# A change to a kernel

A Trainium2 kernel in Tile. Each change is traced through the code before it is run; then its result is given, and at the end why.

## The inputs

From the reference program:

~~~python
D_MODEL = 1024
BATCH = 1
SEQ = 256
DEPTH = 1
MLA_HEADS = 8
MLA_NOPE = 64
MLA_ROPE = 32
MLA_QK = MLA_NOPE + MLA_ROPE
MLA_V = 64
MLA_W = MLA_HEADS * MLA_V
MLA_Q_RANK = 256
MLA_KV_RANK = 128
ROPE_THETA = 10000.0
Q_BLOCK = 128
RWKV_HEADS = 8
RWKV_N = 64
RWKV_W = RWKV_HEADS * RWKV_N
DECAY_LORA = 64
AAA_LORA = 64
GATE_LORA = 128
MIX_W = MLA_W + RWKV_W
MLA_IN = MLA_Q_RANK + MLA_KV_RANK + MLA_ROPE
RWKV_IN = 3 * RWKV_W + DECAY_LORA + AAA_LORA + GATE_LORA
IN_W = MLA_IN + RWKV_IN
N_GROUPS = 4
EXPERTS_PER_GROUP = 8
N_EXPERTS = N_GROUPS * EXPERTS_PER_GROUP
TOP_K = 2
D_EXPERT = 256
NORM_EPS = 1e-6
LNX_EPS = 64e-5
DEPTH_2 = 2
D_PLE = 256
D_POOL = 512
D_CONV = D_MODEL - D_POOL
POOL_WINDOWS = (2, 4, 8, 16)
N_POOL_GROUPS = len(POOL_WINDOWS)
POOL_GROUP_DIM = D_POOL // N_POOL_GROUPS
CONV_WIDTH = 31
D_IN_PROJ = D_POOL + 2 * D_CONV
D_FF_DENSE = 2816
N_EXPERTS_2 = 8
D_FF_EXPERT = 3584
N_DENSE = (DEPTH_2 + 1) // 2
N_MOE = DEPTH_2 // 2
LN_EPS = 1e-5
def setup_inputs(seed=0):
    out = dict(first_inputs(seed))
    for name, value in second_inputs(seed + 1).items():
        if name != "x":
            out[name + "_2"] = value
    return out
def setup_inputs(seed=0):
    import zlib
    import numpy as np
    out = dict(_drawn_inputs(seed))
    spreads = {}
    factors = {'g_cq': 39.512,
     'rw_k_k': 44.671,
     'rw_k_a': 3.895,
     'rw_lnx_g': 7.944,
     'rw_lnx_b': 34.814,
     'b_group': 39.959,
     'b_expert': 22.173,
     'pool_scale_2': 5.848,
     'conv_b_2': 6.229,
     'conv_ln_g_2': 21.887,
     'conv_ln_b_2': 24.998,
     'g_kn': 16.512,
     'g_ckv': 3.293,
     'g_qn': 3.153,
     'g_mla_out': 6.902,
     'g_ffn': 4.526}
    for name, (base, spread) in spreads.items():
        noise = np.random.default_rng([zlib.crc32(name.encode()), seed]).standard_normal(out[name].shape)
        drawn = base * np.exp(spread * noise) if base else spread * noise
        out[name] = __import__('jax').numpy.asarray(drawn.astype(out[name].dtype))
    for name, factor in factors.items():
        out[name] = (out[name] * factor).astype(out[name].dtype)
    return out
~~~

## The kernel

This version passes the check below. Parts that the changes do not touch are left out, as marked.

~~~python
import math
from contextlib import ExitStack
import concourse.bass as bass
import concourse.tile as tile
from concourse import mybir
from concourse.masks import make_identity
F32 = mybir.dt.float32
F32R = mybir.dt.float32r
I32 = mybir.dt.int32
U32 = mybir.dt.uint32
AF = mybir.ActivationFunctionType
ALU = mybir.AluOpType
AX = mybir.AxisListType
PSUM = bass.MemoryType.PSUM
ADD, SUB, MUL = ALU.add, ALU.subtract, ALU.mult
MAX, MIN, EQ = ALU.max, ALU.min, ALU.is_equal
P = 128
D = 1024
KC = D // P
NT = 2
TOK = 256
NEG = -1.0e30
INV_FREQ = [10000.0 ** (-i / 16.0) for i in range(16)]
# ... lines 24 to 26 left out
TWO_PI_INV = 1.0 / (2.0 * math.pi)
class Kern:
    def __init__(self, nc, tc, ctx):
        self.nc, self.tc, self.ctx = nc, tc, ctx
        self.n = 0
        self.const = ctx.enter_context(tc.tile_pool(name="const", bufs=1))
    def nm(self, s):
        self.n += 1
        return f"{s}_{self.n}"
    def psum(self, ctx, bufs=8, name="ps"):
        return ctx.enter_context(self.tc.tile_pool(name=name, bufs=bufs, space=PSUM))
    def ps(self, pool=None):
        return (pool or self.ps_pool).tile([P, 512], F32, tag="ps", name=self.nm("ps"))
    def t(self, pool, shape, dt=F32, tag=None, bufs=None):
        n = self.nm(tag or "t")
        if tag is None:
            tag = n
        kw = {} if bufs is None else {"bufs": bufs}
        return pool.tile(list(shape), dt, tag=tag, name=n, **kw)
    def c(self, shape, dt=F32):
        return self.t(self.const, shape, dt)
    def base_consts(self):
        nc = self.nc
        self.one = self.c([P, 1])
        nc.vector.memset(self.one, 1.0)
        self.ident = self.c([P, P])
        make_identity(nc, self.ident)
        self.ones = self.c([P, P])
        nc.gpsimd.memset(self.ones, 1.0)
        self.upper = self.c([P, P])
        nc.gpsimd.memset(self.upper, 1.0)
        nc.gpsimd.affine_select(out=self.upper, in_=self.upper, pattern=[[1, P]], compare_op=ALU.is_gt,
                                fill=0.0, base=0, channel_multiplier=-1)
    def stream_pools(self, ctx, raw=6, split=3, side="left"):
        tc = self.tc
        self.raw = ctx.enter_context(tc.tile_pool(name="raw", bufs=raw, reuse_waits="tile", side=side))
        self.spl = ctx.enter_context(tc.tile_pool(name="spl", bufs=split, reuse_waits="tile", side=side))
    def load(self, src, kc, n):
        r = self.t(self.raw, [P, kc, n], F32, tag="raw")
        self.nc.sync.dma_start(r, src.rearrange("(k p) n -> p k n", p=P))
        return r
# ... lines 68 to 80 left out
    def mm3(self, out, a, b, first, last):
        mm = self.nc.tensor.matmul
        mm(out, a[0], b[0], start=first, stop=False)
        mm(out, a[0], b[1], start=False, stop=False)
        mm(out, a[1], b[0], start=False, stop=last)
    def warm(self, func, after=None):
        src = self.one if after is None else after
        o = self.c([P, 1])
        self.nc.scalar.activation(o, src, func, scale=0.0, bias=self.one)
# ... lines 90 to 112 left out
    def rstd(self, pool, ss, n, eps, shape=None):
        nc = self.nc
        v = self.t(pool, list(ss.shape), F32, tag="rstd", bufs=4)
        nc.vector.tensor_scalar(v, ss, 1.0 / n, eps, op0=MUL, op1=ADD)
        nc.vector.reciprocal(v, v)
        nc.scalar.activation(v, v, AF.Sqrt)
        return v
    def transpose_rows(self, rows, hi, lo, col=None, bias=None, full=None):
        nc = self.nc
        for c in range(KC):
# ... lines 123 to 133 left out
def mixer1(K, a, x, late, beside):
    nc, tc = K.nc, K.tc
    with ExitStack() as ctx:
        def open_pool(name, bufs=1, side="left"):
            cx = ctx.enter_context(ExitStack())
            p_ = cx.enter_context(tc.tile_pool(name=name, bufs=bufs, reuse_waits="tile", side=side))
            return cx, p_
# ... lines 141 to 144 left out
        tmpA = ctxA.enter_context(tc.tile_pool(name="m1At", bufs=2, reuse_waits="tile"))
        K.stream_pools(ctxA, 4, 3)
        K.ps_pool = K.psum(ctxA)
        T = lambda shape, dt=F32: K.t(pool, shape, dt)
        L = lambda shape, dt=F32: K.t(poolL, shape, dt)
        A = lambda shape, dt=F32: K.t(poolA, shape, dt)
        W = lambda shape, tag, dt=F32, bufs=None: K.t(tmp, shape, dt, tag=tag, bufs=bufs)
        WB = lambda shape, tag, dt=F32, bufs=None: K.t(tmpB, shape, dt, tag=tag, bufs=bufs)
        WC = lambda shape, tag, dt=F32, bufs=None: K.t(tmpC, shape, dt, tag=tag, bufs=bufs)
        WA = lambda shape, tag, dt=F32, bufs=None: K.t(tmpA, shape, dt, tag=tag, bufs=bufs)
# ... lines 155 to 170 left out
        K.transpose_rows(xr, hT[0], hT[1], col=cols["g_mix"])
# ... lines 172 to 210 left out
        pick = T([P, P])
# ... lines 212 to 236 left out
        def feats(col0, width, each):
            for m in range(width // P):
                if m % 2 == 0:
                    w = K.split(early[0] if col0 == 1952 else w_in(col0 + m * P))
                ps = K.ps()
                for c in range(KC):
                    K.mm3(ps[:, :TOK], tuple(z[:, c, (m % 2) * P:(m % 2 + 1) * P] for z in w),
                          tuple(z[:, c, :] for z in hT), c == 0, c == KC - 1)
                each(m, ps[:, :TOK])
        def shifted(dst, ps, f):
            nc.scalar.activation(dst, ps, AF.Copy, scale=omu[:, f:f + 1])
            nc.vector.scalar_tensor_tensor(dst[:, 1:], ps[:, :TOK - 1], cols["mu"][:, f:f + 1], dst[:, 1:],
                                           op0=MUL, op1=ADD)
# ... lines 250 to 262 left out
        sg = A([P, NT, 512])
# ... lines 264 to 280 left out
        SC = -math.exp(-0.5)
# ... lines 282 to 299 left out
        nc.scalar.activation(gam, gam, AF.Exp, scale=SC)
        X = L([P, 4, NT, 6, 64])
        BK = L([P, 4, NT, 4, 64])
        sl = lambda z, c, i, j: z[:, c, :, i:j + 1:j - i, :] if j - i > 1 else z[:, c, :, i:j + 1, :]
        nat = lambda z: z.rearrange("p (t j s) -> p t j s", t=2, j=2)
        rr = A([P, 4, TOK])
        def r_each(m, ps):
            shifted(rr[:, m, :], ps, m)
            nc.vector.tensor_tensor(sl(X, m, 0, 1), nat(rr[:, m, :]), nat(ei[:, m, :]), op=MUL)
# ... lines 309 to 311 left out
        def k_each(m, ps):
            shifted(kr[:, m, :], ps, 4 + m)
            nc.scalar.activation(kk[:, m, :], kr[:, m, :], AF.Copy, scale=cols["k_k"][:, m:m + 1])
            sq = WA([P, TOK], "sq")
            nc.scalar.activation(sq, kk[:, m, :], AF.Square)
            nc.tensor.matmul(kn[32 * m:32 * m + 32, :TOK], bo[:, 48:80], sq, start=True, stop=True)
            ka = WA([P, TOK], "ka")
            nc.vector.tensor_scalar(ka, ag[:, m, :], cols["k_a"][:, m:m + 1], oka[:, m:m + 1], op0=MUL, op1=ADD)
            nc.vector.tensor_tensor(kr[:, m, :], kr[:, m, :], ka, op=MUL)
            nc.vector.tensor_tensor(sl(BK, m, 1, 2), nat(kr[:, m, :]), nat(ev[:, m, :]), op=MUL)
        feats(928, 512, k_each)
        def v_each(m, ps):
            f = 8 + m
            for t in range(NT):
                dst = X[:, m, t, 4:6, :].rearrange("p j s -> p (j s)")
                nc.scalar.activation(dst, ps[:, t * P:(t + 1) * P], AF.Copy, scale=omu[:, f:f + 1])
                lo_ = 1 - t
                nc.vector.scalar_tensor_tensor(dst[:, lo_:], ps[:, t * P + lo_ - 1:t * P + P - 1],
                                               cols["mu"][:, f:f + 1], dst[:, lo_:], op0=MUL, op1=ADD)
# ... lines 331 to 354 left out
        K.ps_pool = K.psum(ctx, 4, "ps1")
        ps_mla = K.psum(ctx, 4, "ps2")
        ctxC, poolC = open_pool("m1C")
        tmpC = ctxC.enter_context(tc.tile_pool(name="m1Ct", bufs=2, reuse_waits="tile"))
# ... lines 359 to 382 left out
        nc.scalar.activation(cos, ang, AF.Sin, scale=0.5)
# ... lines 384 to 406 left out
        SCALE = 96 ** -0.5
# ... lines 408 to 498 left out
        tmpB = ctxB.enter_context(tc.tile_pool(name="m1Bt", bufs=2, reuse_waits="tile", side="right"))
        hf = lambda j: slice(64 * j, 64 * j + 64)
        HG, GR = [], []
# ... lines 502 to 520 left out
        def level(u, lev):
            o = WB([P, 4, P], "Hl", bufs=6)
            nc.gpsimd.tensor_tensor(o, HG[u[0]][:, 4 * u[1]:4 * u[1] + 4, :],
                                    lmask[:, lev, :].unsqueeze(1).to_broadcast([P, 4, P]), op=MUL)
            return o
        def each4(lhs, rhs, n=P):
            ps = K.ps()
            for h in range(4):
                nc.tensor.matmul(ps[:, h * n:(h + 1) * n], lhs[:, h, :], rhs(h), start=True, stop=True)
            return ps[:, :4 * n].rearrange("p (h s) -> p h s", h=4)
# ... lines 531 to 552 left out
        UV = [K.t(poolB, [P, 512]) for _ in range(4)]
        BKr = []
        TPT = K.t(poolB, [P, 4, 4, 64])
        Uv = [K.t(poolB, [P, 8, 64]) for _ in range(NT)]
        for t in range(NT):
# ... lines 558 to 569 left out
            VV = WB([P, 512], "Hl", bufs=6)
# ... lines 571 to 589 left out
        S = None
        for c in range(4):
# ... lines 592 to 630 left out
            if c < 3:
                S = S2
# ... lines 633 to 637 left out
        late_pool = lambda name, bufs: late.enter_context(tc.tile_pool(name=name, bufs=bufs, reuse_waits="tile", side="right"))
        poolD, tmpD = late_pool("m1D", 1), late_pool("m1Dt", 2)
        K.stream_pools(late, 2, 2, "right")
        WD = lambda shape, tag, dt=F32, bufs=None: K.t(tmpD, shape, dt, tag=tag, bufs=bufs)
# ... lines 642 to 672 left out
        for m in range(4):
# ... lines 674 to 678 left out
            nc.vector.scalar_tensor_tensor(cat[1][:, m, :], ps[:, :TOK], gcol, cat[0][:, m, :], op0=MUL, op1=SUB)
    def finish():
        for nh in range(2):
            ps = [K.ps() for _ in range(NT)]
            for h in range(2):
                w = ahead[h] if nh == 0 else w_o(nh, h)
                for t in range(NT):
                    for c in range(4):
                        cc = 4 * h + c
                        K.mm3(ps[t], tuple(z[:, cc, t * P:(t + 1) * P] for z in cat),
                              tuple(z[:, c, :] for z in w), cc == 0, cc == KC - 1)
            for t in range(NT):
                o = x[:, t, nh * 512:(nh + 1) * 512]
                nc.vector.tensor_tensor(o, ps[t], o, op=ADD)
    return finish
def iota_row(K, pool, n, base=0, dt=F32):
    nc = K.nc
    it = K.t(pool, [P, n], I32, tag=f"ioti{n}", bufs=1)
    nc.gpsimd.iota(it, pattern=[[1, n]], base=base, channel_multiplier=0)
    o = K.t(pool, [P, n], F32, tag=f"iotf{n}", bufs=1)
    nc.gpsimd.tensor_copy(o, it)
    return o
def top2(K, pool, vals, iota, n, scale=None):
    nc = K.nc
    W = lambda shape, tag, dt=F32: K.t(pool, shape, dt, tag=tag, bufs=2)
# ... lines 704 to 713 left out
        nc.vector.tensor_tensor(w1, w1, scale, op=MUL)
    nc.vector.tensor_tensor(w2, w1, d, op=MUL)
    return f8, w1, w2
def moe1_small(K, a, pool):
    nc = K.nc
    T = lambda shape: K.t(pool, shape)
    E = 32
# ... lines 721 to 729 left out
def moe1(K, a, x, wpool, small, cap=32):
    nc, tc = K.nc, K.tc
    E, F = 32, 256
    with ExitStack() as ctx:
        def open_pool(name, bufs=1):
            return ctx.enter_context(tc.tile_pool(name=name, bufs=bufs, reuse_waits="tile", side="right"))
        pool, tmp, more = open_pool("e1"), open_pool("e1t", 2), open_pool("e1w")
        T = lambda shape, dt=F32: K.t(pool, shape, dt)
        W = lambda shape, tag, dt=F32, bufs=None: K.t(tmp, shape, dt, tag=tag, bufs=bufs)
        wr, br, gp = small
        iota = iota_row(K, pool, 32)
        slots = iota
# ... lines 742 to 766 left out
        ps = K.ps()
# ... lines 768 to 776 left out
        A, comb, slot, over = T([P, NT, E]), T([P, NT, E]), T([P, NT, E]), T([P, NT, E])
# ... lines 778 to 812 left out
        ps = K.ps()
# ... lines 814 to 828 left out
        acc = [K.ps() for _ in range(4)]
        xg = None
        for g in range(8):
            if g % 2 == 0:
                xg = W([P, KC, 256], "xg")
                for k in range(KC):
# ... lines 835 to 841 left out
                    if k % 2:
                        nc.scalar.activation(xg[:, k, :], ps[:, :256], AF.Copy, scale=gp[:, k:k + 1])
                    else:
                        nc.vector.tensor_scalar(xg[:, k, :], ps[:, :256], gp[:, k:k + 1], None, op0=MUL)
            wg, wd = [], []
            for e in range(4 * g, 4 * g + 4):
                w = K.t(more if e % 6 == 5 else wpool, [P, 2, KC, F], F32, tag="gu")
                nc.sync.dma_start(w[:, 0], a["w_gate"][0, e].rearrange("(p k) f -> p k f", k=KC))
                nc.sync.dma_start(w[:, 1], a["w_up"][0, e].rearrange("(p k) f -> p k f", k=KC))
# ... lines 851 to 857 left out
            for k in range(KC):
                for e in range(4):
                    nc.tensor.matmul(ps[32 * e:32 * e + 32, :], xg[:, k, o + 32 * e:o + 32 * e + 32], wg[e][:, :, k, :],
                                     start=(k == 0), stop=(k == KC - 1))
            sg = W([P, F], "sg", bufs=1)
            nc.scalar.activation(sg, ps[:, :F], AF.Silu)
            hid = W([P, F], "hid")
            nc.vector.tensor_tensor(hid.rearrange("q (k p) -> q p k", k=2), sg.rearrange("q (p k) -> q p k", k=2),
                                    ps[:, F:].rearrange("q (p k) -> q p k", k=2), op=MUL)
            pt = K.ps()
            for k in range(2):
                nc.tensor.transpose(pt[:, k * P:(k + 1) * P], hid[:, k * P:(k + 1) * P], K.ident)
            hT = W([P, 2, P], "hT")
            nc.scalar.activation(hT, pt[:, :256].rearrange("p (k s) -> p k s", k=2), AF.Copy)
            pt = K.ps()
            for t in range(NT):
                nc.tensor.transpose(pt[:, t * P:(t + 1) * P], hotf[:, t, g * P:(g + 1) * P], K.ident)
            hotT = W([P, TOK], "hotT", F32R)
            nc.vector.tensor_copy(hotT, pt[:, :TOK])
            if g == 0:
                cw = T([P, 8])
                ps = K.ps()
                for q in range(8):
                    for t in range(NT):
                        nc.tensor.matmul(ps[:, q * 4:q * 4 + 4], hotf[:, t, q * P:(q + 1) * P], comb[:, t, 4 * q:4 * q + 4],
                                         start=(t == 0), stop=(t == 1))
                for e in range(4):
# ... lines 885 to 887 left out
            for h in range(2):
                ps = K.ps()
                hs = slice(h * 512, (h + 1) * 512)
                for k in range(2):
                    for e in range(4):
                        nc.tensor.matmul(ps[32 * e:32 * e + 32, :], hT[:, k, 32 * e:32 * e + 32], wd[e][:, k, hs],
                                         start=(k == 0), stop=(k == 1))
                nc.scalar.activation(dh[0][:, hs], ps, AF.Copy, scale=cw[:, g:g + 1])
                nc.vector.scalar_tensor_tensor(dh[1][:, hs], ps, cw[:, g:g + 1], dh[0][:, hs], op0=MUL, op1=SUB)
                for t in range(NT):
                    for z in dh:
                        nc.tensor.matmul(acc[2 * t + h], hotT[:, t * P:(t + 1) * P], z[:, hs],
                                         start=(g == 0 and z is dh[0]), stop=(g == 7 and z is dh[1]))
        for t in range(NT):
            for h in range(2):
                o = x[:, t, h * 512:(h + 1) * 512]
                nc.vector.tensor_tensor(o, acc[2 * t + h], o, op=ADD)
        ps = K.ps()
        for t in range(NT):
            nc.tensor.matmul(ps[:, :E], K.ones, A[:, t, :], start=(t == 0), stop=(t == 1))
        most, mosti = T([P, 1]), T([P, 1], I32)
        nc.vector.tensor_reduce(most, ps[:, :E], axis=AX.X, op=MAX)
        nc.vector.tensor_copy(mosti, most)
        n = nc.values_load(mosti[0:1, 0:1], min_val=0, max_val=TOK)
        with tc.If(n > cap):
            tT = W([P, KC, TOK], "xg")
            for k in range(KC):
                ps = K.ps()
                for t in range(NT):
                    for i in range(2):
                        nc.tensor.matmul(ps[:, t * P:(t + 1) * P], xn[i].bitcast(F32)[:, t, k * P:(k + 1) * P], K.ident,
                                         start=(i == 0), stop=(i == 1))
                nc.vector.tensor_scalar(tT[:, k, :], ps[:, :TOK], gp[:, k:k + 1], None, op0=MUL)
            with tc.For_i(0, E, 1) as e:
                w = K.t(wpool, [P, 2, KC, F], F32, tag="gu")
                nc.sync.dma_start(w[:, 0], a["w_gate"][0, bass.ds(e, 1)].rearrange("e (p k) f -> p (e k) f", k=KC))
                nc.sync.dma_start(w[:, 1], a["w_up"][0, bass.ds(e, 1)].rearrange("e (p k) f -> p (e k) f", k=KC))
                v = K.t(wpool, [P, 2, D], F32, tag="dn")
                nc.sync.dma_start(v, a["w_down"][0, bass.ds(e, 1)].rearrange("e (p k) d -> p (e k) d", k=2))
                for t in range(NT):
                    ps = K.ps()
                    for k in range(KC):
                        nc.tensor.matmul(ps, tT[:, k, t * P:(t + 1) * P], w[:, :, k, :], start=(k == 0), stop=(k == KC - 1))
                    sg, hid = W([P, F], "sg", bufs=1), W([P, F], "hid")
                    nc.scalar.activation(sg, ps[:, :F], AF.Silu)
                    nc.vector.tensor_tensor(hid.rearrange("q (k p) -> q p k", k=2), sg.rearrange("q (p k) -> q p k", k=2),
                                            ps[:, F:].rearrange("q (p k) -> q p k", k=2), op=MUL)
                    pt = K.ps()
                    for k in range(2):
                        nc.tensor.transpose(pt[:, k * P:(k + 1) * P], hid[:, k * P:(k + 1) * P], K.ident)
                    hT = W([P, 2, P], "hT")
                    nc.scalar.activation(hT, pt[:, :256].rearrange("p (k s) -> p k s", k=2), AF.Copy)
                    for h in range(2):
                        ps = K.ps()
                        for k in range(2):
                            nc.tensor.matmul(ps, hT[:, k, :], v[:, k, h * 512:(h + 1) * 512], start=(k == 0), stop=(k == 1))
                        o = x[:, t, h * 512:(h + 1) * 512]
                        nc.vector.scalar_tensor_tensor(o, ps, over[:, t, 0:1], o, op0=MUL, op1=ADD)
                sh = W([P, NT, E], "sh")
                nc.vector.tensor_copy(sh, over)
                nc.vector.tensor_copy(over[:, :, 0:E - 1], sh[:, :, 1:E])
ALPHA = 4.0 ** 0.25
PARTS = 4
class Block2:
    def __init__(self, K, a, x):
        self.K, self.a, self.x = K, a, x
    def room(self, pool, xg_bufs):
        self.pool, self.xg_bufs = pool, xg_bufs
        self.pw = self.T([P, NT, D])
    def phase(self, name, f, *args):
        with self.K.tc.tile_pool(name=name, bufs=2, reuse_waits="tile") as self.tmp:
            f(*args)
    def T(self, shape, dt=F32):
        return self.K.t(self.pool, shape, dt)
    def W(self, shape, tag, dt=F32, bufs=None):
        return self.K.t(self.tmp, shape, dt, tag=tag, bufs=bufs)
    def pair(self, tag="xT", bufs=1):
        return (self.W([P, KC, TOK], tag + "h", F32R, bufs), self.W([P, KC, TOK], tag + "l", F32R, bufs))
    def params(self, pool):
        with self.K.tc.tile_pool(name="pst", bufs=2, side="right") as tmp:
            self.params_(pool, tmp)
    def params_(self, pool, tmp):
        K, a = self.K, self.a
        row = lambda ap: ap.rearrange("l (n p) -> (l n) p", p=P)
        self.cols = K.columns(pool, [
            ("scale", row(a["pool_scale_2"])), ("cb", row(a["conv_b_2"])), ("lg", row(a["conv_ln_g_2"])),
            ("lb", row(a["conv_ln_b_2"]))] + [
            (f"w{l}", a["conv_w_2"][l].rearrange("j (c p) -> (j c) p", p=P)) for l in range(2)], tmp)
    def pads(self):
        K, nc = self.K, self.K.nc
        self.rc = self.W([P, 4, TOK], "rc", bufs=1)
        cnt = iota_row(K, self.tmp, 16, base=1)
        for g in range(4):
            nc.gpsimd.memset(self.rc[:, g, 16:], 1.0 / (2 << g))
            nc.gpsimd.tensor_scalar(self.rc[:, g, :16], cnt, float(2 << g), None, op0=MIN)
        nc.vector.reciprocal(self.rc[:, :, :16], self.rc[:, :, :16])
        self.vpad = self.W([P, 4, TOK + 30], "vpad", bufs=1)
        nc.gpsimd.memset(self.vpad[:, :, 0:30], 0.0)
        self.upad = self.W([P, 4, TOK + 16], "upad", bufs=1)
        nc.gpsimd.memset(self.upad[:, :, 0:16], 0.0)
    def rows_T(self, hl):
        K, nc = self.K, self.K.nc
        for t in range(NT):
            for q in range(2):
                ps = K.ps()
                for c in range(4):
                    cc = 4 * q + c
                    nc.tensor.transpose(ps[:, c * P:(c + 1) * P], self.x[:, t, cc * P:(cc + 1) * P], K.ident)
                o = lambda z: z[:, 4 * q:4 * q + 4, t * P:(t + 1) * P]
                K.split(ps.rearrange("p (c t) -> p c t", c=4), hi=o(hl[0]), lo=o(hl[1]))
    def feat(self, hl, wh, m, ps):
        K = self.K
        k0 = 0
        total = sum(w[0].shape[1] for w in wh)
        for w in wh:
            for c in range(w[0].shape[1]):
                K.mm3(ps, tuple(z[:, c, m * P:(m + 1) * P] for z in w), tuple(z[:, k0 + c, :] for z in hl),
                      k0 + c == 0, k0 + c == total - 1)
            k0 += w[0].shape[1]
    def quarter(self, src, q, h):
        return self.K.split(self.K.load(src[q * 512:(q + 1) * 512, h * 512:(h + 1) * 512], 4, 512), parts=PARTS)
    def rows_out(self, hl, src, acc, halves=(0, 1), ahead={}):
        K = self.K
        for q in halves:
            for h in range(2):
                w = ahead[q, h] if (q, h) in ahead else self.quarter(src, q, h)
                for t in range(NT):
                    for c in range(4):
                        cc = 4 * q + c
                        K.mm3(acc[t][h], tuple(z[:, cc, t * P:(t + 1) * P] for z in hl),
                              tuple(z[:, c, :] for z in w), cc == 0, cc == KC - 1)
    def norm(self, acc, gname, bname, l, tag="gb", bufs=1):
        K, nc, a, x = self.K, self.K.nc, self.a, self.x
        gb = self.W([P, 2, D], tag, bufs=bufs)
        nc.scalar.dma_start(gb[:, 0, :], a[gname][l:l + 1, :].to_broadcast([P, D]))
        nc.scalar.dma_start(gb[:, 1, :], a[bname][l:l + 1, :].to_broadcast([P, D]))
        for t in range(NT):
            st = self.W([P, 2, 6], "bst")
            for h in range(2):
                o = x[:, t, h * 512:(h + 1) * 512]
                if acc is not None:
                    nc.vector.scalar_tensor_tensor(o, o, ALPHA, acc[t][h], op0=MUL, op1=ADD)
                nc.vector.bn_stats(st[:, h, :], o)
            mv = self.W([P, 2], "mv")
            nc.vector.bn_aggr(mv, st.rearrange("p a b -> p (a b)"))
            rs = K.rstd(self.tmp, mv[:, 1:2], 1, 1e-5)
            o = x[:, t, :]
            nc.vector.scalar_tensor_tensor(o, o, mv[:, 0:1], gb[:, 0, :], op0=SUB, op1=MUL)
            nc.vector.scalar_tensor_tensor(o, o, rs, gb[:, 1, :], op0=MUL, op1=ADD)
    def mixer_part(self, l):
        self.mixer(l)
        self.ple_part(l)
    def mixer(self, l):
        K, nc, a, x = self.K, self.K.nc, self.a, self.x
        col = lambda n, m: self.cols[n][:, 4 * l + m:4 * l + m + 1]
        self.pads()
        xT = self.pair()
        self.rows_T(xT)
        win = a["w_in_2"][l]
        blk = lambda c0: [K.split(K.load(win[q * 512:(q + 1) * 512, c0:c0 + 512], 4, 512), parts=PARTS) for q in range(2)]
        taps = lambda m, j: self.cols[f"w{l}"][:, 4 * j + m:4 * j + m + 1]
        w = blk(0)
        pw = self.W([P, 4, P], "poolw", bufs=1)
        nc.scalar.dma_start(pw, a["pool_w_2"][l].rearrange("g c d -> c g d"))
        ds = []
        for m in range(4):
            ps = K.ps()
            self.feat(xT, w, m, ps[:, :TOK])
            u = self.upad[:, m, :]
            nc.scalar.activation(u[:, 16:], ps[:, :TOK], AF.Copy)
            s0 = u
            for q in range(m + 1):
                s1 = self.W([P, TOK + 16], "win", bufs=3)
                nc.gpsimd.tensor_copy(s1[:, 0:1 << q], s0[:, 0:1 << q])
                nc.gpsimd.tensor_tensor(s1[:, 1 << q:], s0[:, 1 << q:], s0[:, :TOK + 16 - (1 << q)], op=ADD)
                s0 = s1
            d = self.W([P, TOK], "pd", bufs=4)
            nc.gpsimd.tensor_tensor(d, s0[:, 16:], self.rc[:, m, :], op=MUL)
            nc.gpsimd.tensor_tensor(d, d, u[:, 16:], op=SUB)
            ds.append(d)
        wg, wv = blk(1024), blk(512)
        y = self.W([P, 4, TOK], "cy", bufs=1)
        for m in range(4):
            pg, pv = K.ps(), K.ps()
            self.feat(xT, wg, m, pg[:, :TOK])
            self.feat(xT, wv, m, pv[:, :TOK])
            sg = self.W([P, TOK], "sgate")
            nc.scalar.activation(sg, pg[:, :TOK], AF.Sigmoid)
            v = self.vpad[:, m, :]
            nc.vector.tensor_tensor(v[:, 30:], sg, pv[:, :TOK], op=MUL)
        for j in range(31):
            for m in range(2):
                v = self.vpad[:, m, j:j + TOK]
                if j == 0:
                    nc.vector.tensor_scalar(y[:, m, :], v, taps(m, 0), col("cb", m), op0=MUL, op1=ADD)
                else:
                    nc.vector.scalar_tensor_tensor(y[:, m, :], v, taps(m, j), y[:, m, :], op0=MUL, op1=ADD)
        for m in range(2, 4):
            ps = K.ps()
            for j in range(31):
                if j % 16 == 0:
                    diag = self.W([P, 16, P], "diag", bufs=2)
                if j % 2:
                    nc.scalar.activation(diag[:, j % 16, :], K.ident, AF.Copy, scale=taps(m, j))
                else:
                    nc.gpsimd.tensor_scalar(diag[:, j % 16, :], K.ident, taps(m, j), None, op0=MUL)
                nc.tensor.matmul(ps[:, :TOK], diag[:, j % 16, :], self.vpad[:, m, j:j + TOK], start=(j == 0), stop=(j == 30))
            nc.scalar.activation(y[:, m, :], ps[:, :TOK], AF.Identity, bias=col("cb", m))
        cat = self.pair("cat")
        for m in range(4):
            ps = K.ps()
            nc.tensor.matmul(ps[:, :TOK], pw[:, m, :], ds[m], start=True, stop=True)
            nc.scalar.activation(cat[0][:, m, :], ps[:, :TOK], AF.Copy, scale=col("scale", m))
            nc.vector.scalar_tensor_tensor(cat[1][:, m, :], ps[:, :TOK], col("scale", m), cat[0][:, m, :], op0=MUL, op1=SUB)
        wo = {(0, h): self.quarter(a["w_out_2"][l], 0, h) for h in range(2)}
        ps = K.ps()
        for m in range(4):
            nc.tensor.matmul(ps[:, :TOK], K.ones, y[:, m, :], start=(m == 0), stop=(m == 3))
        acc = [[K.ps() for _ in range(2)] for _ in range(NT)]
        sq = self.W([P, 4, TOK], "rc", bufs=1)
        self.rows_out(cat, a["w_out_2"][l], acc, (0,), wo)
        for m in range(4):
            nc.vector.scalar_tensor_tensor(y[:, m, :], ps[:, :TOK], -1.0 / 512, y[:, m, :], op0=MUL, op1=ADD)
            nc.scalar.activation(sq[:, m, :], y[:, m, :], AF.Square)
        ps = K.ps()
        for m in range(4):
            nc.tensor.matmul(ps[:, :TOK], K.ones, sq[:, m, :], start=(m == 0), stop=(m == 3))
        rs = K.rstd(self.tmp, ps[:, :TOK], 512, 1e-5)
        sp = self.W([P, KC, TOK], "xTl", F32R, 1)
        sp = (sp[:, 0:4, :], sp[:, 4:8, :])
        for m in range(4):
            nc.vector.tensor_tensor(y[:, m, :], y[:, m, :], rs, op=MUL)
            nc.scalar.activation(y[:, m, :], y[:, m, :], AF.Silu, scale=col("lg", m), bias=col("lb", m))
            K.split(y[:, m, :], hi=sp[0][:, m, :], lo=sp[1][:, m, :])
        w = [K.split(K.load(a["conv_pw_2"][l], 4, 512), parts=PARTS)]
        for m in range(4):
            ps = K.ps()
            self.feat(sp, w, m, ps[:, :TOK])
            K.split(ps[:, :TOK], hi=cat[0][:, 4 + m, :], lo=cat[1][:, 4 + m, :])
        self.rows_out(cat, a["w_out_2"][l], acc, (1,))
        self.norm(acc, "ln1_g_2", "ln1_b_2", l, tag="xTh")
    def ple_part(self, l):
        K, nc, a = self.K, self.K.nc, self.a
# ... lines 1131 to 1135 left out
        for c in range(2):
            ps = K.ps()
            for t in range(NT):
                nc.tensor.transpose(ps[:, t * P:(t + 1) * P], pr[t][:, c * P:(c + 1) * P], K.ident)
            K.split(ps[:, :TOK], hi=pT[0][:, c, :], lo=pT[1][:, c, :])
        w = K.split(K.load(a["ple_w_2"][l], 2, D), parts=PARTS)
# ... lines 1142 to 1148 left out
    def ple(self, l):
        K, nc, a, x = self.K, self.K.nc, self.a, self.x
        xT = self.pair()
        self.rows_T(xT)
        acc = [[K.ps() for _ in range(2)] for _ in range(NT)]
        self.rows_out(xT, a["ple_gate_w_2"][l], acc)
        for t in range(NT):
            for h in range(2):
                g = self.W([P, 512], "pg")
                nc.scalar.activation(g, acc[t][h], AF.Sigmoid)
                nc.vector.tensor_tensor(g, g, self.pw[:, t, h * 512:(h + 1) * 512], op=MUL)
                o = x[:, t, h * 512:(h + 1) * 512]
                nc.vector.tensor_tensor(o, o, g, op=ADD)
    def dense(self):
        K, nc, a = self.K, self.K.nc, self.a
        xT = self.pair()
        self.rows_T(xT)
        acc = [[K.ps() for _ in range(2)] for _ in range(NT)]
        nf = 2816 // P
        todo = None
        for f in range(nf + 1):
            u, m = divmod(f, 2)
            if f < nf:
# ... lines 1172 to 1177 left out
                self.feat(xT, w3, m, ps[:, TOK:])
                sg, hd = self.W([P, TOK], "fsg"), self.W([P, TOK], "fhd")
                nc.scalar.activation(sg, ps[:, :TOK], AF.Silu)
                nc.vector.tensor_tensor(hd, sg, ps[:, TOK:], op=MUL)
                hh = K.split(hd, hi=self.W([P, TOK], "fhh", F32R), lo=self.W([P, TOK], "fhl", F32R))
            if todo is not None:
                f_, hh_ = todo
                if f_ % 2 == 0:
                    w2 = K.split(K.load(a["dense_w2_2"][0, f_ * P:f_ * P + 256, :], 2, D))
                for t in range(NT):
                    for h in range(2):
                        K.mm3(acc[t][h], tuple(z[:, t * P:(t + 1) * P] for z in hh_),
                              tuple(z[:, f_ % 2, h * 512:(h + 1) * 512] for z in w2), f_ == 0, f_ == nf - 1)
            todo = (f, hh)
        self.norm(acc, "ln2_g_2", "ln2_b_2", 0)
    def moe(self, cap=P):
        K, nc, tc, a, x = self.K, self.K.nc, self.K.tc, self.a, self.x
        E, NS = 8, 7
        wr = self.W([P, KC, E], "wr", bufs=1)
        nc.scalar.dma_start(wr, a["router_w_2"][0].rearrange("(k p) n -> p k n", p=P))
        iota = iota_row(K, self.pool, P)
        xT = (self.W([P, KC, TOK], "xgh", F32R, self.xg_bufs), self.W([P, KC, TOK], "xgl", F32R, self.xg_bufs))
        self.rows_T(xT)
        wr = K.split(wr, hi=self.W([P, KC, E], "wrh", F32R, 1), lo=self.W([P, KC, E], "wrl", F32R, 1))
        ps = K.ps()
        n = 0
        for z in wr:
            for r in xT:
                for k in range(KC):
                    nc.tensor.matmul(ps[:E, :TOK], z[:, k, :], r[:, k, :], start=(n == 0), stop=(n == 4 * KC - 1))
                    n += 1
        lT = self.W([P, 512], "sg")[:E, :TOK]
        nc.vector.tensor_copy(lT, ps[:E, :TOK])
        lg = K.ps()
        for t in range(NT):
            nc.tensor.transpose(lg[:, t * E:(t + 1) * E], lT[:, t * P:(t + 1) * P], K.ident[:E, :E])
        lt = self.W([P, NT, E], "lt")
        nc.vector.tensor_copy(lt, lg[:, :NT * E].rearrange("p (t e) -> p t e", t=2))
        A, comb, slot = self.T([P, NT, E]), self.T([P, NT, E]), self.T([P, NT, E])
        it = iota[:, :E]
        for t in range(NT):
            f8, w1, w2 = top2(K, self.tmp, lt[:, t, :], iota, E)
            c1, o1 = self.W([P, E], "c1"), self.W([P, E], "o1")
            nc.vector.tensor_scalar(o1, it, f8[:, 0:1], None, op0=EQ)
            nc.vector.scalar_tensor_tensor(A[:, t, :], it, f8[:, 1:2], o1, op0=EQ, op1=ADD)
            nc.vector.tensor_scalar(c1, it, f8[:, 0:1], w1, op0=EQ, op1=MUL)
            nc.vector.tensor_scalar(comb[:, t, :], it, f8[:, 1:2], w2, op0=EQ, op1=MUL)
            nc.vector.tensor_tensor(comb[:, t, :], comb[:, t, :], c1, op=ADD)
        ps = K.ps()
        for t in range(NT):
            o = ps[:, t * E:(t + 1) * E]
            nc.tensor.matmul(o, K.upper, A[:, t, :], start=True, stop=(t == 0))
            if t == 1:
                nc.tensor.matmul(o, K.ones, A[:, 0, :], start=False, stop=True)
        nc.vector.scalar_tensor_tensor(slot, ps[:, :2 * E].rearrange("p (t e) -> p t e", t=2), 1.0, A, op0=ADD, op1=MUL)
        nc.vector.tensor_scalar(slot, slot, -1.0, None, op0=ADD)
        xs = (self.W([P, NT, D], "xTh", F32R, 1), self.W([P, NT, D], "xTl", F32R, 1))
        for t in range(NT):
            nc.scalar.activation(xs[0][:, t, :], x[:, t, :], AF.Copy)
            nc.gpsimd.tensor_tensor(xs[1][:, t, :], x[:, t, :], xs[0][:, t, :], op=SUB)
        slots = iota
        if cap < P:
            slots = self.T([P, P])
            nc.gpsimd.tensor_copy(slots, iota)
            nc.gpsimd.memset(slots[:, cap:], -7.0)
        ps = K.ps()
        for t in range(NT):
            nc.tensor.matmul(ps[:, :E], K.ones, A[:, t, :], start=(t == 0), stop=(t == 1))
        most, cnt = self.T([P, 1]), self.T([P, E])
        mosti, cnti = self.T([P, 1], I32), self.T([P, E], I32)
        nc.vector.tensor_copy(cnt, ps[:, :E])
        nc.vector.tensor_reduce(most, cnt, axis=AX.X, op=MAX)
        nc.vector.tensor_copy(mosti, most)
        nc.vector.tensor_copy(cnti, cnt)
        for t in range(NT):
            nc.scalar.mul(x[:, t, :], x[:, t, :], ALPHA)
        def gather(hots, n, g):
            for k in range(KC):
                ps = K.ps()
                for i in range(2):
                    for t in range(NT):
                        nc.tensor.matmul(ps[:, i * n:(i + 1) * n], xs[i][:, t, k * P:(k + 1) * P], hots(t),
                                         start=(t == 0), stop=(t == NT - 1))
                nc.scalar.activation(g[0][:, k, :n], ps[:, :n], AF.Copy)
                nc.vector.tensor_copy(g[1][:, k, :n], ps[:, n:2 * n])
        def half(src, g, off, s):
            c0 = s * 512
            ps = K.ps()
            for q in range(2):
                w = K.split(K.load(src[q * 512:(q + 1) * 512, c0:c0 + 512], 4, 512))
                for c in range(4):
                    cc = 4 * q + c
                    K.mm3(ps, tuple(z[:, cc, off:off + P] for z in g), tuple(z[:, c, :] for z in w),
                          cc == 0, cc == KC - 1)
            return ps
        def hidden(pg, pu):
            sg, hd = self.W([P, 512], "sg"), self.W([P, 512], "hd")
            nc.scalar.activation(sg, pg, AF.Silu)
            nc.vector.tensor_tensor(hd, sg, pu, op=MUL)
            return hd
        def turned(hd):
            pt = K.ps()
            for c in range(4):
                nc.tensor.transpose(pt[:, c * P:(c + 1) * P], hd[:, c * P:(c + 1) * P], K.ident)
            hT = (self.W([P, 512], "hTh", F32R), self.W([P, 512], "hTl", F32R))
            return K.split(pt, hi=hT[0], lo=hT[1])
        def down(w2, hT, acc, s):
            c0 = s * 512
            for q in range(2):
                w = K.split(K.load(w2[c0 + q * 256:c0 + (q + 1) * 256, :], 2, D))
                for c in range(2):
                    cc = 2 * q + c
                    for h in range(2):
                        K.mm3(acc[h], tuple(z[:, cc * P:(cc + 1) * P] for z in hT),
                              tuple(z[:, c, h * 512:(h + 1) * 512] for z in w),
                              s == 0 and cc == 0, s == NS - 1 and cc == 3)
        def finish(acc, hotT, weight):
            for h in range(2):
                d = (self.W([P, 512], "dh", F32R, 1), self.W([P, 512], "dl", F32R, 1))
                K.split(acc[h], hi=d[0], lo=d[1])
                for t in range(NT):
                    ps = K.ps()
                    for i in range(2):
                        nc.tensor.matmul(ps, hotT[:, t, :], d[i], start=(i == 0), stop=(i == 1))
                    o = x[:, t, h * 512:(h + 1) * 512]
                    nc.vector.scalar_tensor_tensor(o, ps, weight(t), o, op0=MUL, op1=ADD)
        def transposed(hots):
            ps = K.ps()
            for t in range(NT):
                nc.tensor.transpose(ps[:, t * P:(t + 1) * P], hots(t).bitcast(F32), K.ident)
            hotT = self.W([P, NT, P], "hotT", F32R)
            nc.vector.tensor_copy(hotT, ps[:, :TOK].rearrange("p (t q) -> p t q", t=2))
            return hotT
        def pair_of(e):
            h = self.W([P, NT, 2, P], "hot", F32R)
            for t in range(NT):
                for i in range(2):
                    nc.vector.tensor_scalar(h[:, t, i, :], slots, slot[:, t, e + i:e + i + 1], None, op0=EQ)
            g = (self.W([P, KC, TOK], "xgh", F32R, self.xg_bufs), self.W([P, KC, TOK], "xgl", F32R, self.xg_bufs))
            gather(lambda t: h[:, t].rearrange("p e s -> p (e s)"), 2 * P, g)
            return g, h
        todo = None
        gs = {0: pair_of(0)}
        accs = {}
        for i in range(E * NS + 1):
            e, s = divmod(i, NS)
            if e < E:
                g = gs[e // 2][0]
                pg = half(a["exp_w1_2"][0, e], g, (e % 2) * P, s)
            if todo is not None:
                e_, s_, hd_ = todo
                hT = turned(hd_)
            if e < E:
                pu = half(a["exp_w3_2"][0, e], g, (e % 2) * P, s)
                hd = hidden(pg, pu)
            if e % 2 and s == NS - self.xg_bufs and e + 1 < E:
                gs[e // 2 + 1] = pair_of(e + 1)
            if todo is not None:
                if s_ == 0:
                    accs[e_] = [K.ps() for _ in range(2)]
                down(a["exp_w2_2"][0, e_], hT, accs[e_], s_)
                if s_ == NS - 1:
                    finish(accs[e_], transposed(lambda t: gs[e_ // 2][1][:, t, e_ % 2, :]), lambda t: comb[:, t, e_:e_ + 1])
            todo = (e, s, hd)
        n = nc.values_load(mosti[0:1, 0:1], min_val=0, max_val=TOK)
        with tc.If(n > cap):
            for r0 in range(cap, TOK, P):
                sl, cb, ci = self.W([P, NT, E], "fsl", bufs=1), self.W([P, NT, E], "fcb", bufs=1), self.W([P, E], "fci", F32, 1)
                nc.vector.tensor_scalar(sl, slot, -float(r0), None, op0=ADD)
                nc.vector.tensor_copy(cb, comb)
                nc.vector.tensor_copy(ci, cnt)
                with tc.For_i(0, E, 1) as e:
                    ce = self.W([P, 1], "fce", I32, 1)
                    nc.vector.tensor_copy(ce, ci[:, 0:1])
                    ne_ = nc.values_load(ce[0:1, 0:1], min_val=0, max_val=TOK)
                    with tc.If(ne_ > r0):
                        h2 = self.W([P, NT, P], "fhot", F32R, 1)
                        for t in range(NT):
                            nc.vector.tensor_scalar(h2[:, t, :], iota, sl[:, t, 0:1], None, op0=EQ)
                        g = (self.W([P, KC, TOK], "xgh", F32R, self.xg_bufs), self.W([P, KC, TOK], "xgl", F32R, self.xg_bufs))
                        gather(lambda t: h2[:, t, :], P, g)
                        hotT = transposed(lambda t: h2[:, t, :])
                        pick = lambda n_: a[n_][0, bass.ds(e, 1)].rearrange("e k f -> (e k) f")
                        acc = [K.ps() for _ in range(2)]
                        for s in range(NS):
                            hd = hidden(half(pick("exp_w1_2"), g, 0, s), half(pick("exp_w3_2"), g, 0, s))
                            down(pick("exp_w2_2"), turned(hd), acc, s)
                        finish(acc, hotT, lambda t: cb[:, t, 0:1])
                    for z, shp in ((sl, [P, NT, E]), (cb, [P, NT, E])):
                        s2 = self.W(shp, "fsh", bufs=2)
                        nc.vector.tensor_copy(s2, z)
                        nc.vector.tensor_copy(z[:, :, 0:E - 1], s2[:, :, 1:E])
                    s3 = self.W([P, E], "fs3", bufs=1)
                    nc.vector.tensor_copy(s3, ci)
                    nc.vector.tensor_copy(ci[:, 0:E - 1], s3[:, 1:E])
        self.norm(None, "ln2_g_2", "ln2_b_2", 1, tag="xgh", bufs=self.xg_bufs)
def whole(tc, a, out):
    nc = tc.nc
    with ExitStack() as ctx:
        K = Kern(nc, tc, ctx)
        x = K.c([P, NT, D])
        for t in range(NT):
            nc.sync.dma_start(x[:, t, :], a["x"][0, t * P:(t + 1) * P, :])
        K.base_consts()
        B = Block2(K, a, x)
        b2c = ctx.enter_context(tc.tile_pool(name="b2c", bufs=1))
        with ExitStack() as late:
            small = []
            def beside():
                B.params(b2c)
                small.extend(moe1_small(K, a, b2c))
            w_out = mixer1(K, a, x, late, beside)
            K.ps_pool = K.psum(ctx)
            c1 = ctx.enter_context(ExitStack())
            wpool = c1.enter_context(tc.tile_pool(name="wp", bufs=5, reuse_waits="tile"))
            w_out()
        moe1(K, a, x, wpool, small)
        c1.close()
        with ExitStack() as c2:
            pool = c2.enter_context(tc.tile_pool(name="b2", bufs=1, reuse_waits="tile"))
            K.stream_pools(c2, 5, 4)
            B.room(pool, 2)
            for l in range(2):
                B.phase(f"mix{l}", B.mixer_part, l)
                if l == 0:
                    B.phase("ffn", B.dense)
                else:
                    B.phase("moe", B.moe)
                B.phase(f"ple{l}", B.ple, l)
        nc.sync.dma_start(out.rearrange("b (t p) d -> p (b t) d", p=P), x)
_INS = ['x', 'positions', 'g_mix', 'w_in', 'g_cq', 'w_uq', 'g_ckv', 'w_uk', 'w_uv', 'g_qn', 'g_kn', 'g_mla_out',
        'rw_mu', 'rw_w0', 'rw_w2', 'rw_a0', 'rw_a2', 'rw_g2', 'rw_k_k', 'rw_k_a', 'rw_r_k', 'rw_lnx_g', 'rw_lnx_b',
        'w_o', 'g_ffn', 'w_group', 'b_group', 'w_expert', 'b_expert', 'w_gate', 'w_up', 'w_down', 'p_2', 'w_in_2',
        'pool_w_2', 'pool_scale_2', 'conv_w_2', 'conv_b_2', 'conv_ln_g_2', 'conv_ln_b_2', 'conv_pw_2', 'w_out_2',
        'ln1_g_2', 'ln1_b_2', 'dense_w1_2', 'dense_w3_2', 'dense_w2_2', 'router_w_2', 'exp_w1_2', 'exp_w3_2',
        'exp_w2_2', 'ln2_g_2', 'ln2_b_2', 'ple_gate_w_2', 'ple_w_2']
_OUT = ((1, 256, 1024), 'float32')
def kernel(**inputs):
    import numpy as _np
    import concourse.bacc as _bacc
    from concourse.bass_utils import run_bass_kernel_spmd as _run
    nc = _bacc.Bacc("TRN2", target_bir_lowering=False, num_devices=1)
    arrays, args = {}, {}
    for name in _INS:
        a = _np.ascontiguousarray(inputs[name])
        arrays[f"in_{name}_dram"] = a
        args[name] = nc.dram_tensor(f"in_{name}_dram", a.shape, mybir.dt.from_np(a.dtype), kind="ExternalInput").ap()
    dt = mybir.dt.from_np(_np.dtype(_OUT[1]))
    out = nc.dram_tensor("out_0_dram", _OUT[0], dt, kind="ExternalOutput").ap()
    with tile.TileContext(nc) as tc:
        whole(tc, args, out)
    r = _run(nc, [arrays], core_ids=[0])
    return r.results[0]["out_0_dram"]
~~~

## The check

Each version is built for the chip and then run in the instruction-level simulator with its race detector on. The run must end, and the outputs must be finite and agree with the reference within bounds. A version can fail by a data race, a semaphore race, a deadlock, NaN or inf, wrong values, a read of memory that it has not written, or a refusal by the build. The simulator fills memory that was never written with NaN and refuses most reads of bytes that still belong to an earlier tile. Tile gives a tile its slot at its first write; tiles of one tag take their slots in the order in which the code first writes them, while other ready work may be reordered; a deadlock over slots is found when the kernel is built.

## Change 1, to the kernel above

~~~diff
--- before.py
+++ after.py
@@ -948,6 +948,7 @@
                 nc.vector.tensor_copy(over[:, :, 0:E - 1], sh[:, :, 1:E])
 ALPHA = 4.0 ** 0.25
 PARTS = 4
+AT = 0
 class Block2:
     def __init__(self, K, a, x):
         self.K, self.a, self.x = K, a, x
@@ -1270,8 +1271,8 @@
                     K.mm3(ps, tuple(z[:, cc, off:off + P] for z in g), tuple(z[:, c, :] for z in w),
                           cc == 0, cc == KC - 1)
             return ps
-        def hidden(pg, pu):
-            sg, hd = self.W([P, 512], "sg"), self.W([P, 512], "hd")
+        def hidden(pg, pu, tag="hd", bufs=2):
+            sg, hd = self.W([P, 512], "sg"), self.W([P, 512], tag, bufs=bufs)
             nc.scalar.activation(sg, pg, AF.Silu)
             nc.vector.tensor_tensor(hd, sg, pu, op=MUL)
             return hd
@@ -1316,11 +1317,45 @@
             g = (self.W([P, KC, TOK], "xgh", F32R, self.xg_bufs), self.W([P, KC, TOK], "xgl", F32R, self.xg_bufs))
             gather(lambda t: h[:, t].rearrange("p e s -> p (e s)"), 2 * P, g)
             return g, h
+        def rest():
+            n = nc.values_load(mosti[0:1, 0:1], min_val=0, max_val=TOK)
+            with tc.If(n > cap):
+                for r0 in range(cap, TOK, P):
+                    sl, cb, ci = self.W([P, NT, E], "fsl", bufs=1), self.W([P, NT, E], "fcb", bufs=1), self.W([P, E], "fci", F32, 1)
+                    nc.vector.tensor_scalar(sl, slot, -float(r0), None, op0=ADD)
+                    nc.vector.tensor_copy(cb, comb)
+                    nc.vector.tensor_copy(ci, cnt)
+                    with tc.For_i(0, E, 1) as e:
+                        ce = self.W([P, 1], "fce", I32, 1)
+                        nc.vector.tensor_copy(ce, ci[:, 0:1])
+                        ne_ = nc.values_load(ce[0:1, 0:1], min_val=0, max_val=TOK)
+                        with tc.If(ne_ > r0):
+                            h2 = self.W([P, NT, P], "fhot", F32R, 1)
+                            for t in range(NT):
+                                nc.vector.tensor_scalar(h2[:, t, :], iota, sl[:, t, 0:1], None, op0=EQ)
+                            g = (self.W([P, KC, TOK], "xgh", F32R, self.xg_bufs), self.W([P, KC, TOK], "xgl", F32R, self.xg_bufs))
+                            gather(lambda t: h2[:, t, :], P, g)
+                            hotT = transposed(lambda t: h2[:, t, :])
+                            pick = lambda n_: a[n_][0, bass.ds(e, 1)].rearrange("e k f -> (e k) f")
+                            acc = [K.ps() for _ in range(2)]
+                            for s in range(NS):
+                                hd = hidden(half(pick("exp_w1_2"), g, 0, s), half(pick("exp_w3_2"), g, 0, s), "fhd", 1)
+                                down(pick("exp_w2_2"), turned(hd), acc, s)
+                            finish(acc, hotT, lambda t: cb[:, t, 0:1])
+                        for z, shp in ((sl, [P, NT, E]), (cb, [P, NT, E])):
+                            s2 = self.W(shp, "fsh", bufs=2)
+                            nc.vector.tensor_copy(s2, z)
+                            nc.vector.tensor_copy(z[:, :, 0:E - 1], s2[:, :, 1:E])
+                        s3 = self.W([P, E], "fs3", bufs=1)
+                        nc.vector.tensor_copy(s3, ci)
+                        nc.vector.tensor_copy(ci[:, 0:E - 1], s3[:, 1:E])
         todo = None
         gs = {0: pair_of(0)}
         accs = {}
         for i in range(E * NS + 1):
             e, s = divmod(i, NS)
+            if i == E * NS - AT:
+                rest()
             if e < E:
                 g = gs[e // 2][0]
                 pg = half(a["exp_w1_2"][0, e], g, (e % 2) * P, s)
@@ -1339,37 +1374,6 @@
                 if s_ == NS - 1:
                     finish(accs[e_], transposed(lambda t: gs[e_ // 2][1][:, t, e_ % 2, :]), lambda t: comb[:, t, e_:e_ + 1])
             todo = (e, s, hd)
-        n = nc.values_load(mosti[0:1, 0:1], min_val=0, max_val=TOK)
-        with tc.If(n > cap):
-            for r0 in range(cap, TOK, P):
-                sl, cb, ci = self.W([P, NT, E], "fsl", bufs=1), self.W([P, NT, E], "fcb", bufs=1), self.W([P, E], "fci", F32, 1)
-                nc.vector.tensor_scalar(sl, slot, -float(r0), None, op0=ADD)
-                nc.vector.tensor_copy(cb, comb)
-                nc.vector.tensor_copy(ci, cnt)
-                with tc.For_i(0, E, 1) as e:
-                    ce = self.W([P, 1], "fce", I32, 1)
-                    nc.vector.tensor_copy(ce, ci[:, 0:1])
-                    ne_ = nc.values_load(ce[0:1, 0:1], min_val=0, max_val=TOK)
-                    with tc.If(ne_ > r0):
-                        h2 = self.W([P, NT, P], "fhot", F32R, 1)
-                        for t in range(NT):
-                            nc.vector.tensor_scalar(h2[:, t, :], iota, sl[:, t, 0:1], None, op0=EQ)
-                        g = (self.W([P, KC, TOK], "xgh", F32R, self.xg_bufs), self.W([P, KC, TOK], "xgl", F32R, self.xg_bufs))
-                        gather(lambda t: h2[:, t, :], P, g)
-                        hotT = transposed(lambda t: h2[:, t, :])
-                        pick = lambda n_: a[n_][0, bass.ds(e, 1)].rearrange("e k f -> (e k) f")
-                        acc = [K.ps() for _ in range(2)]
-                        for s in range(NS):
-                            hd = hidden(half(pick("exp_w1_2"), g, 0, s), half(pick("exp_w3_2"), g, 0, s))
-                            down(pick("exp_w2_2"), turned(hd), acc, s)
-                        finish(acc, hotT, lambda t: cb[:, t, 0:1])
-                    for z, shp in ((sl, [P, NT, E]), (cb, [P, NT, E])):
-                        s2 = self.W(shp, "fsh", bufs=2)
-                        nc.vector.tensor_copy(s2, z)
-                        nc.vector.tensor_copy(z[:, :, 0:E - 1], s2[:, :, 1:E])
-                    s3 = self.W([P, E], "fs3", bufs=1)
-                    nc.vector.tensor_copy(s3, ci)
-                    nc.vector.tensor_copy(ci[:, 0:E - 1], s3[:, 1:E])
         self.norm(None, "ln2_g_2", "ln2_b_2", 1, tag="xgh", bufs=self.xg_bufs)
 def whole(tc, a, out):
     nc = tc.nc
~~~

### Trace

1. The diff, hunk by hunk.
- Hunk 1 adds `AT = 0`.
- Hunk 2 gives `hidden` a `tag` and `bufs` for `hd`. The defaults `"hd"`, 2 equal the `bufs=2` of the phase pool.
- Hunk 3 wraps the overflow block in `rest()`. It uses tags `fsl`, `fcb`, `fci`, `fce`, `fhot`, `xgh`, `xgl`, `ps`, `sg`, `hotT`, `hTh`, `hTl`, `dh`, `dl`, `raw`, the `spl` pool, `fsh`, `fs3`, and a new tag `fhd` ([P, 512] f32, 1 slot). It calls `rest()` when `i == E * NS - AT`.
- Hunk 4 removes the same block from after the loop.

2. Where the call lands. E = 8 and NS = 7, so `i` runs 0..56 and the call is at i = 56, where `divmod(56, 7)` gives e = 8, s = 0. On that trip `e < E` is false, and `e % 2` is 0. What follows `rest()` in program order is `turned(hd_)` with todo = (7, 6, hd), `down(..., accs[7], 6)`, `transposed` of `gs[3][1]`, and `finish`. The If block is scheduled as one unit, so every tile written before it starts and still to be read once it ends holds its slot across it.

3. Tiles live across the block.
- `hd` of trip 55: one `hd` slot.
- `accs[7]`: made at i = 50 (todo = (7, 0)), first written by `down` there, last read in `finish` at i = 56. Two PSUM banks.
- `gs[3][1]` (`hot`), made at e = 5, `s == NS - self.xg_bufs` = 5, so i = 40. One of two `hot` slots.
- `gs[3][0]` (`xgh`, `xgl`): last read by `half` at i = 55, so free before the block.
- `hT` of trip 55 is consumed by `down` in trip 55. The `hT` for (7, 6) is made after the block.
- `pg`, `pu` of trip 55 are read by `hidden` in trip 55.

4. Do the slots suffice inside the block?
- `hd`: the block now uses `fhd`, through `hidden(..., "fhd", 1)`, so the held `hd` is not contested. With one slot, `fhd` for s+1 waits for the four transposes in `turned` of s, which need only a `ps` bank and `fhd` of s. No cycle forms.
- `hot`: the block uses `fhot`, so the tag is untouched.
- `xgh`/`xgl`: two slots, both released by step 3, one needed.
- `hotT`: two slots. The one from expert 6 (i = 49) is released, and expert 7's comes after the block.
- `dh`/`dl` (1 slot): the previous holder is `finish` of expert 6, complete before the block.
- `sg`: its last reader is the `tensor_tensor` in trip 55.
- `raw` (5) and `spl` (4): the `w` tiles are local to `half` and `down`. `split` is left out, so its tags are not followed further.

5. PSUM count. `K.ps_pool = K.psum(ctx)` has 8 slots of [P, 512] f32, one 2 KiB bank each. `accs[7]` holds 2, leaving 6. Inside the block:
- `gather` takes one per k and frees it after two copies.
- `transposed` takes one and frees it at its copy.
- `acc` takes 2 from the first `down` to `finish`.
- In trip s, `half` twice gives 2 live banks, and `turned` takes 1.
The peak need is 2 + 2 + 2 = 6, or 7 if `pt` overlaps, against 8. In `finish` it is 2 + 2 + 1. Is the order of first writes consistent? `acc` is declared before the `half` tiles but written after them, and the slot comes at first write, so pg, pu, pt, acc[0], acc[1] come in turn, each finding a free bank or one whose readers are earlier in the program. The pool is a free pool of slots, so the two held banks are simply not offered.

6. The open accumulation group. `accs[7]` got `start` at `s == 0 and cc == 0` (i = 50) and gets `stop` at i = 56, after the block. Could a `start=True` matmul in the block clear its bits? The Trainium skill, "PSUM — Partial Sum Buffer", states that a first matmul clears the written-bits only of the bank that holds its output, on the quadrants it writes. Each `ps` tile fills a whole bank and `accs[7]` keeps its two, so the block's matmuls land elsewhere. The bits stay set until another first matmul covers that bank, so the resumed `mm3` calls with `first` false add.

7. Reads inside the block: who has written them?
- `mosti`, `cnt`: the `tensor_copy` lines before the loop.
- `slot`, `comb`, `iota`: written before the loop in `self.pool`. The block shifts only the copies `sl`, `cb`, `ci`, so `comb[:, t, 7:8]` is intact for the later `finish`.
- `xs` (`xTh`, `xTl`, 1 slot): written before the loop, and no tile of those tags is made in between.
`rest` binds `e`, `s`, `g`, `hd`, `n` as its own locals, since it assigns them. The outer `e` = 8, `todo` and `hd` are therefore unchanged, and `todo = (e, s, hd)` still finds the `hd` of trip 55.

8. Updates of `x`. Both `finish` calls do `o = ps * weight + o`. The block's additions now precede expert 7's. The sum differs only in rounding order, and Tile orders the read-modify-writes on `x` through its access history. The `nc.scalar.mul(..., ALPHA)` lines precede both. `self.norm(None, ..., tag="xgh", bufs=self.xg_bufs)` follows everything, with a `gb` of 2 × 1024 × 4 = 8 KiB, the same size as [P, 8, 256] f32r.

9. Runtime path. The mean load is 256 × 2 / 8 = 64 tokens per expert against cap = 128, so the branch is probably not taken. The block then touches nothing and the tail of expert 7 proceeds from the `hd` and `accs[7]` of before. If taken, steps 4 to 8 cover it.

10. Space. `fhd` adds 2 KiB per partition to the `moe` phase pool.
- Shared with all phases: `x` 8, `raw` 5 × 8 = 40, `pw` 8, and `spl` 4 slots of sizes set in `split`.
- The `moe` tags, in KiB: `xgh`+`xgl` 32, `xTh`+`xTl` 16, `sg` 4, `hd` 4, `hTh`+`hTl` 8, `hot` 4, `hotT` 2, `dh`+`dl` 4, `fhot` 1, small tags about 2, `fhd` 2, for about 79.
- The `mix` phase, on the same base and passing: `xTh`+`xTl` 16, `cat` 16, `rc` 4, `vpad` 4.5, `upad` 4.25, `poolw` 2, `win` 3.2, `pd` 4, `cy` 4, `sgate` 2, `diag` 16, `rstd` 4, for about 80, plus the tags of `ple_part`, partly left out.
The `moe` phase also adds about 1.5 KiB of tiles to `b2`. The two totals are close, and the full sum against the limit cannot be formed without `split`. The margin is unproven, but the growth is small.

11. Weighing. No printed line gives a race, a stale read or a slot cycle. The riskiest new arrangement is `accs[7]`, `hd` and `hot` held across the If and its loop. It is closed by `"fhd", 1`, by the separate `fhot` tag, and by the PSUM peak of 7 in 8 banks. The residual risks are a slot deadlock at build if held slots count less favourably inside the nested blocks, and the extra 2 KiB of SBUF. The forecast is a pass.

Verdict before the run: it passes the check (chance of passing: 77 in 100).

### Result

The version deadlocked.

~~~text
DeadlockException: Deadlock detected!
Tile ps_2818_15271 (needed by I-15230, BassTileConditionalBlock from kernel.py::1322) is waiting for a slot of tag 'ps' of pool 'ps' (bufs=8); only 2 of that tag's slots are held (by ps_2678_14563, ps_2679_14564), but this control-flow block can't start until as many are free as its body uses.
If the tiles on a line above must be live at the same time, raise bufs= for their tag or give some of them another tag.
  line 1431, in kernel: with tile.TileContext(nc) as tc:
~~~

## Trying a fix

The message says the block at line 1322, the If in `rest()`, cannot start: tag `ps` has 8 slots, and `ps_2678` and `ps_2679`, two consecutive names, are held. They are the pair `accs[7]`, written from i = 50 and read by `finish` at i = 56, after the block. Step 5 counted a live peak of 7 banks including them, but the block reserves what its body uses, and six free slots are too few. The body makes 8 + 1 + 2 + 7 × 3 + 4 = 36 `ps` tiles, likely rotated through all 8. `AT = 0` set this off. A repair needs a call between experts, with no pair open. At the top of i = 50, `accs[6]` is finished and `accs[7]` unwritten, so `AT = 6` suffices; PSUM has no spare bank for another tag.

~~~diff
--- before.py
+++ after.py
@@ -949,5 +949,5 @@
 ALPHA = 4.0 ** 0.25
 PARTS = 4
-AT = 0
+AT = 6
 class Block2:
     def __init__(self, K, a, x):
~~~

At i = 50 all eight `ps` slots can be released before the block. Held across it are one `hd`, one `hot` and one pair `xgh`/`xgl` of `gs[3]`, still read by `half` afterwards. The body uses `fhd` and `fhot`, and makes one `xgh`/`xgl` pair against the one free slot of each, since `gs[2]` ended by i = 42. The two slots of `sg`, `hTh` and `hTl` are free. The 2 KiB of `fhd` remains the main uncertainty; a pass is likely. Chance of passing: 85 in 100.

The patched version passed the check.

The run confirms that a call at i = 50, with no `accs` pair held, removes the deadlock and that the added SBUF fits; it does not show exactly how many `ps` slots the body is charged or whether the run took the branch, and the patched version was not run on a chip. The patch cures the fault for the check and keeps `rest()` inside the loop. It gives up the place at the last trip: the block now stands six trips earlier. `AT = 13`, i = 43, is likewise between pairs, but was not run. A call between experts is one repair and not, as said above, a need: the message also names another tag, and a tag for the `accs` pair taken out of the eight banks was not tried.

## Why change 1 failed

The deciding rule comes from the message: a control-flow block cannot start until as many slots of a tag are free as its body uses for the tiles that it allocates. Here the pair's release needs the `down` and `finish` placed after the block, so each waits for the other. Before the change the block stood after the loop, where every `finish` precedes it and no `ps` tile is live.

On a chip. The build stops while the instructions are being ordered, so no program exists and nothing reaches a chip.

The trace in hindsight. Step 5 went wrong: "The pool is a free pool of slots, so the two held banks are simply not offered." Its count of 6, or 7 with `pt`, is a count of live tiles. It assumed without checking that a block takes slots tile by tile. Steps 2 and 3, which hold, had noted that the block is scheduled as one unit and that `accs[7]` is held across it. The change itself had separated `hd` with `"fhd", 1`, and `ps` got no such separation; the patched version separates it in time instead.

Step 9's likelihood of the branch has no bearing, since the deadlock is found at build, and its "steps 4 to 8 cover it" falls with step 5. Step 11 was wrong that no printed line gives "a slot cycle", and it closed the risk with "the PSUM peak of 7 in 8 banks", which does not close it, though it listed a slot deadlock at build as residual.

To carry over. When a control-flow block such as a `tc.If` is placed where tiles may be live across it, list each tag that has a tile written before the block and read after it, and check whether the body also allocates that tag. Compare the free slots with what the whole body may be charged at entry, not with its peak of live tiles.
